# Reordering the end of the level loop and the start of attention: PSUM homes of the last level, the last two rotary steps, and the first score block on PE, ACT and DVE

A Trainium2 kernel in raw Bass, reviewed for correctness before it was run.

## The reference

~~~python
import math
import jax, jax.numpy as jnp
from jax import lax
import numpy as np
D_MODEL = 1024
BATCH = 1
SEQ = 512
DEPTH = 2
DEC_BATCH = 8
DEC_SEQ = 8
PAST_LEN = 4096
PAGE_SIZE = 128
HEAD_DIM = 64
HG_HEADS = 4
HG_DK = 64
HG_DV = 64
ATT_HEADS = 6
GLA_HEADS = 6
GLA_DK = 32
GLA_DV = 64
GLA_GATE_RANK = 16
GLA_TAU = 16.0
MIX_WIDTH = HG_HEADS * HG_DV + ATT_HEADS * HEAD_DIM + GLA_HEADS * GLA_DV
D_FF = 4 * D_MODEL
D_PLE = 256
ROPE_THETA = 500000.0
ROT_FRACTION = 4
DILATED_PATTERNS = ((128, 1), (512, 4), (2048, 16))
MAX_WINDOW = 2048
QUERY_BLOCK = 128
RECUR_CHUNK = 64
EPS = 1e-6
IN_SPLITS = (HG_HEADS * HG_DK, HG_HEADS * HG_DK, HG_HEADS * HG_DV, HG_HEADS * HG_DV,
             ATT_HEADS * HEAD_DIM, ATT_HEADS * HEAD_DIM, ATT_HEADS * HEAD_DIM,
             GLA_HEADS * GLA_DK, GLA_HEADS * GLA_DK, GLA_HEADS * GLA_DV, GLA_GATE_RANK, GLA_HEADS * GLA_DV)
D_IN = sum(IN_SPLITS)
kernel_name = 'hybrid_hgrn2_dilated_gla_decode_step'
def rms_norm(x, w):
    x32 = x.astype(jnp.float32)
    y = x32 * lax.rsqrt(jnp.mean(x32 * x32, axis=-1, keepdims=True) + EPS)
    return (y * w.astype(jnp.float32)).astype(x.dtype)
def partial_rotary(x, pos):
    rd = x.shape[-1] // ROT_FRACTION
    half = rd // 2
    inv = jnp.exp(-math.log(ROPE_THETA) * jnp.arange(half, dtype=jnp.float32) * (2.0 / rd))
    ang = pos[:, None] * inv[None, :]
    cos = jnp.cos(ang)[None, :, None, :]
    sin = jnp.sin(ang)[None, :, None, :]
    x32 = x.astype(jnp.float32)
    x1 = x32[..., :half]
    x2 = x32[..., half:rd]
    out = jnp.concatenate([x1 * cos - x2 * sin, x2 * cos + x1 * sin, x32[..., rd:]], axis=-1)
    return out.astype(x.dtype)
def gated_linear_recurrence(q, k, v, log_f, s0):
    B, T, H, Dk = q.shape
    Dv = v.shape[-1]
    c = min(RECUR_CHUNK, T)
    n = -(-T // c)
    pad = n * c - T
    def prep(a):
        a = jnp.pad(a.astype(jnp.float32), ((0, 0), (0, pad), (0, 0), (0, 0)))
        return jnp.moveaxis(a.reshape(B, n, c, H, a.shape[-1]), 1, 0)
    qs, ks, vs, gs = prep(q), prep(k), prep(v), prep(log_f)
    causal = jnp.tril(jnp.ones((c, c), dtype=bool))[None, :, :, None, None]
    def step(S, blk):
        qc, kc, vc, gc = blk
        b = jnp.cumsum(gc, axis=1)
        o_inter = jnp.einsum('bthk,bhkv->bthv', qc * jnp.exp(b), S)
        diff = b[:, :, None] - b[:, None, :]
        decay = jnp.exp(jnp.where(causal, diff, -jnp.inf))
        A = jnp.einsum('bthk,bshk,btshk->bths', qc, kc, decay)
        o_intra = jnp.einsum('bths,bshv->bthv', A, vc)
        b_last = b[:, -1]
        k_dec = kc * jnp.exp(b_last[:, None] - b)
        S_new = jnp.exp(b_last)[..., None] * S + jnp.einsum('bshk,bshv->bhkv', k_dec, vc)
        return S_new, o_inter + o_intra
    S_T, o = lax.scan(step, s0.astype(jnp.float32), (qs, ks, vs, gs))
    o = jnp.moveaxis(o, 0, 1).reshape(B, n * c, H, Dv)[:, :T]
    return o.astype(v.dtype), S_T.astype(s0.dtype)
def dilated_window_attention(q, k_all, v_all, q_start):
    B, T, H, Dh = q.shape
    bs = QUERY_BLOCK if T % QUERY_BLOCK == 0 else T
    nb = T // bs
    qb = jnp.moveaxis(q.reshape(B, nb, bs, H, Dh), 1, 0)
    scale = Dh ** -0.5
    def block(args):
        bidx, qc = args
        iq = q_start + bidx * bs + jnp.arange(bs)
        q32 = qc.astype(jnp.float32) * scale
        outs, lses = [], []
        for (w, d) in DILATED_PATTERNS:
            n_keys = w // d + 1
            kidx = iq[:, None] - d * jnp.arange(n_keys)[None, :]
            valid = kidx >= 0
            kidx = jnp.maximum(kidx, 0)
            kg = k_all[:, kidx].astype(jnp.float32)
            vg = v_all[:, kidx].astype(jnp.float32)
            s = jnp.einsum('bqhd,bqnhd->bhqn', q32, kg)
            s = jnp.where(valid[None, None], s, -jnp.inf)
            lse = jax.nn.logsumexp(s, axis=-1)
            p = jnp.exp(s - lse[..., None])
            outs.append(jnp.einsum('bhqn,bqnhd->bqhd', p, vg))
            lses.append(lse)
        wts = jax.nn.softmax(jnp.stack(lses, axis=0), axis=0)
        wts = jnp.transpose(wts, (0, 1, 3, 2))[..., None]
        return jnp.sum(wts * jnp.stack(outs, axis=0), axis=0).astype(q.dtype)
    o = lax.map(block, (jnp.arange(nb), qb))
    return jnp.moveaxis(o, 0, 1).reshape(B, T, H, Dh)
def trunk_layer(h, p_i, s_hgrn, s_gla, k_past, v_past, pos_offset, lb,
                norm_pre_mix, w_in, hgrn_norm, attn_norm, gla_w_gate2, gla_b_gate, gla_norm, w_out,
                norm_post_mix, norm_pre_mlp, w_up, w_down, norm_post_mlp, w_ple_gate, w_ple):
    B, T, _ = h.shape
    xn = rms_norm(h, norm_pre_mix)
    proj = xn @ w_in
    split_points = [int(v) for v in np.cumsum(IN_SPLITS)[:-1]]
    hq, hf, hi, hg, aq, ak, av, gq, gk, gv, g_lr, gr = jnp.split(proj, split_points, axis=-1)
    def heads(a, n):
        return a.reshape(B, T, n, -1)
    lb_h = lb.reshape(HG_HEADS, HG_DK)
    f = lb_h + (1.0 - lb_h) * jax.nn.sigmoid(heads(hf, HG_HEADS).astype(jnp.float32))
    o_h, s_hgrn_new = gated_linear_recurrence(heads(hq, HG_HEADS), 1.0 - f, heads(hi, HG_HEADS), jnp.log(f), s_hgrn)
    o_h = rms_norm(o_h, hgrn_norm.reshape(HG_HEADS, HG_DV)) * jax.nn.silu(heads(hg, HG_HEADS))
    pos = jnp.arange(T, dtype=jnp.float32) + pos_offset
    qa = partial_rotary(heads(aq, ATT_HEADS), pos)
    ka = partial_rotary(heads(ak, ATT_HEADS), pos)
    k_all = jnp.concatenate([k_past, ka.astype(k_past.dtype)], axis=1)
    v_all = jnp.concatenate([v_past, heads(av, ATT_HEADS).astype(v_past.dtype)], axis=1)
    o_a = dilated_window_attention(qa, k_all, v_all, k_past.shape[1]).reshape(B, T, -1)
    o_a = rms_norm(o_a, attn_norm)
    L = k_all.shape[1]
    new_len = min(MAX_WINDOW, L)
    k_buf = k_all[:, L - new_len:]
    v_buf = v_all[:, L - new_len:]
    log_a = jax.nn.log_sigmoid((g_lr @ gla_w_gate2 + gla_b_gate).astype(jnp.float32)) / GLA_TAU
    o_g, s_gla_new = gated_linear_recurrence(heads(gq, GLA_HEADS) * (GLA_DK ** -0.5), heads(gk, GLA_HEADS),
                                             heads(gv, GLA_HEADS), heads(log_a, GLA_HEADS), s_gla)
    o_g = rms_norm(o_g, gla_norm.reshape(GLA_HEADS, GLA_DV)) * jax.nn.silu(heads(gr, GLA_HEADS))
    mix = jnp.concatenate([o_h.reshape(B, T, -1), o_a, o_g.reshape(B, T, -1)], axis=-1) @ w_out
    h = h + rms_norm(mix, norm_post_mix)
    u = jnp.square(jax.nn.relu(rms_norm(h, norm_pre_mlp) @ w_up))
    h = h + rms_norm(u @ w_down, norm_post_mlp)
    h = h + jax.nn.sigmoid(h @ w_ple_gate) * (p_i @ w_ple)
    return h, s_hgrn_new, s_gla_new, k_buf, v_buf
def setup_inputs(seed: int = 0) -> dict:
    key = jax.random.key(seed)
    ks = jax.random.split(key, 24)
    f32 = jnp.float32
    win = min(MAX_WINDOW, PAST_LEN)
    def nrm(k, shape, scale):
        return jax.random.normal(k, shape, f32) * scale
    def gain(k, n):
        return 1.0 + 0.1 * jax.random.normal(k, (DEPTH, n), f32)
    return {
        'x_prompt': nrm(ks[0], (BATCH, SEQ, D_MODEL), 1.0),
        'x_sample': nrm(ks[1], (DEC_BATCH, DEC_SEQ, D_MODEL), 1.0),
        'state_hgrn': nrm(ks[2], (DEPTH, DEC_BATCH, HG_HEADS, HG_DK, HG_DV), 0.5),
        'state_gla': nrm(ks[3], (DEPTH, DEC_BATCH, GLA_HEADS, GLA_DK, GLA_DV), 0.5),
        'cache_k': nrm(ks[4], (DEPTH, DEC_BATCH, win, ATT_HEADS, HEAD_DIM), 1.0),
        'cache_v': nrm(ks[5], (DEPTH, DEC_BATCH, win, ATT_HEADS, HEAD_DIM), 1.0),
        'p_prompt': nrm(ks[6], (DEPTH, BATCH, SEQ, D_PLE), 1.0),
        'p_sample': nrm(ks[7], (DEPTH, DEC_BATCH, DEC_SEQ, D_PLE), 1.0),
        'norm_pre_mix': gain(ks[8], D_MODEL),
        'w_in': nrm(ks[9], (DEPTH, D_MODEL, D_IN), D_MODEL ** -0.5),
        'hgrn_lb': nrm(ks[10], (DEPTH, HG_HEADS * HG_DK), 0.5),
        'hgrn_norm': gain(ks[11], HG_HEADS * HG_DV),
        'attn_norm': gain(ks[12], ATT_HEADS * HEAD_DIM),
        'gla_w_gate2': nrm(ks[13], (DEPTH, GLA_GATE_RANK, GLA_HEADS * GLA_DK), GLA_GATE_RANK ** -0.5),
        'gla_b_gate': nrm(ks[14], (DEPTH, GLA_HEADS * GLA_DK), 0.1),
        'gla_norm': gain(ks[15], GLA_HEADS * GLA_DV),
        'w_out': nrm(ks[16], (DEPTH, MIX_WIDTH, D_MODEL), MIX_WIDTH ** -0.5),
        'norm_post_mix': gain(ks[17], D_MODEL),
        'norm_pre_mlp': gain(ks[18], D_MODEL),
        'w_up': nrm(ks[19], (DEPTH, D_MODEL, D_FF), D_MODEL ** -0.5),
        'w_down': nrm(ks[20], (DEPTH, D_FF, D_MODEL), D_FF ** -0.5),
        'norm_post_mlp': gain(ks[21], D_MODEL),
        'w_ple_gate': nrm(ks[22], (DEPTH, D_MODEL, D_MODEL), D_MODEL ** -0.5),
        'w_ple': nrm(ks[23], (DEPTH, D_PLE, D_MODEL), D_PLE ** -0.5),
    }
def reference(x_prompt, x_sample, state_hgrn, state_gla, cache_k, cache_v, p_prompt, p_sample,
              norm_pre_mix, w_in, hgrn_lb, hgrn_norm, attn_norm, gla_w_gate2, gla_b_gate, gla_norm, w_out,
              norm_post_mix, norm_pre_mlp, w_up, w_down, norm_post_mlp, w_ple_gate, w_ple):
    lb_cum = jnp.cumsum(jax.nn.softmax(hgrn_lb.astype(jnp.float32), axis=0), axis=0)
    lower_bounds = lb_cum - lb_cum[0:1]
    bp = x_prompt.shape[0]
    dt = x_prompt.dtype
    zero_hgrn = jnp.zeros((bp, HG_HEADS, HG_DK, HG_DV), dt)
    zero_gla = jnp.zeros((bp, GLA_HEADS, GLA_DK, GLA_DV), dt)
    zero_kv = jnp.zeros((bp, 0, ATT_HEADS, HEAD_DIM), dt)
    hp, hs = x_prompt, x_sample
    hgrn_p, gla_p, kp, vp = [], [], [], []
    hgrn_s, gla_s, ksm, vsm = [], [], [], []
    for i in range(DEPTH):
        w = (norm_pre_mix[i], w_in[i], hgrn_norm[i], attn_norm[i], gla_w_gate2[i], gla_b_gate[i], gla_norm[i],
             w_out[i], norm_post_mix[i], norm_pre_mlp[i], w_up[i], w_down[i], norm_post_mlp[i],
             w_ple_gate[i], w_ple[i])
        hp, sh, sg, kb, vb = trunk_layer(hp, p_prompt[i], zero_hgrn, zero_gla, zero_kv, zero_kv, 0,
                                         lower_bounds[i], *w)
        hgrn_p.append(sh); gla_p.append(sg); kp.append(kb); vp.append(vb)
        hs, sh, sg, kb, vb = trunk_layer(hs, p_sample[i], state_hgrn[i], state_gla[i], cache_k[i], cache_v[i],
                                         PAST_LEN, lower_bounds[i], *w)
        hgrn_s.append(sh); gla_s.append(sg); ksm.append(kb); vsm.append(vb)
    return (hp, hs,
            jnp.stack(hgrn_p), jnp.stack(gla_p), jnp.stack(kp), jnp.stack(vp),
            jnp.stack(hgrn_s), jnp.stack(gla_s), jnp.stack(ksm), jnp.stack(vsm))
_drawn_inputs = setup_inputs
def setup_inputs(seed=0):
    import zlib
    import numpy as np
    out = dict(_drawn_inputs(seed))
    spreads = {}
    factors = {}
    for name, (base, spread) in spreads.items():
        noise = np.random.default_rng([zlib.crc32(name.encode()), seed]).standard_normal(out[name].shape)
        drawn = base * np.exp(spread * noise) if base else spread * noise
        out[name] = __import__('jax').numpy.asarray(drawn.astype(out[name].dtype))
    for name, factor in factors.items():
        out[name] = (out[name] * factor).astype(out[name].dtype)
    return out
~~~

## The kernel before

This version passed the check below.

Parts that the change does not touch are left out, as marked.

~~~python
import math
from contextlib import ExitStack
import numpy as np
import concourse.bass as bass
from concourse import mybir
from concourse.alu_op_type import AluOpType as ALU
F32 = mybir.dt.float32
F32R = mybir.dt.float32r
U32 = mybir.dt.uint32
ACT = mybir.ActivationFunctionType
AX_X = mybir.AxisListType.X
P = 128
D_MODEL, DEPTH = 1024, 2
SEQ, DEC_BATCH, DEC_SEQ = 512, 8, 8
NEW = DEC_BATCH * DEC_SEQ
T = SEQ + NEW
HALF = T // 2
KT = D_MODEL // P
D_FF = 4 * D_MODEL
FT = D_FF // P
PAST, WIN = 4096, 2048
CH = 64
NC = SEQ // CH
TT = SEQ // P
EPS = 1e-6
ROPE_THETA = 500000.0
PATTERNS = ((128, 1), (512, 4), (2048, 16))
NEG = -1e30
KEYS = 1280
KC = KEYS // P
KEPT = WIN - DEC_SEQ
PAIRS = DEC_BATCH // 2
ROUNDS, ACROSS = 3, 4
QCOLS = 96
COLS = KEYS + NEW
# ... lines 36 to 41 left out
PIECES = 2 * ACROSS * ROUNDS
KBUF, VBUF = 9, 9
# ... lines 44 to 47 left out
R_OUT = R_IN2 + len(IN2)
R_PLE = R_OUT + KT
R_UP = R_PLE + 2
KD = 4
CHUNKS = FT // KD
SLOTS = FT // 2
PLAIN = 6
FAST = PLAIN // 2
# ... lines 56 to 60 left out
ENDING = [(CHUNKS - 1, 0), (CHUNKS - 1, 1), (CHUNKS - 1, 2), (CHUNKS - 2, 3), (CHUNKS - 1, 3)]
WORK = [w for s in range(SLOTS) for w in [("up", 2 * s), ("up", 2 * s + 1)] + beside(s)] + ENDING
R_OF = {w: R_UP + i for i, w in enumerate(WORK)}
assert len(R_OF) == 2 * FT
R_GATE = R_UP + len(WORK)
UNITS = R_GATE + KT
RAW = 4
SPLITS = 3
FIRST = 2
SPLIT = list(range(FIRST, R_PLE))
# ... lines 71 to 75 left out
PRODUCTS = [("A11", 0, 0, "B11", 0), ("A12", 0, 1, "B21", 1), ("S1", 1, 0, "T1", 5), ("S2", 1, 1, "T2", 2),
            ("S4", 2, 0, "B22", 3), ("S3", 2, 1, "T3", 4), ("A22", 3, 0, "T4", 6)]
NP = len(PRODUCTS)
T_MADE = ["D1", "T1", "T2", "T3", "T4"]
T_ORDER = ["T1", "T2", "T3", "T4"]
HEADS = 10
HEAD_AT = [(0, 0, 64), (0, 64, 64), (1, 0, 64), (1, 64, 64)] + \
          [(2, 32 * j, 32) for j in range(4)] + [(3, 0, 32), (3, 32, 32)]
GROUPS = [(0, 2), (1, 3), (4, 8), (5, 9), (6,), (7,)]
SLOT = {h: i for i, h in enumerate([h for g in GROUPS for h in g])}
FIRST_SLOT = [sum(len(g) for g in GROUPS[:i]) for i in range(len(GROUPS))]
LEVELS = [0, 1, 2, 4, 8, 16, 32]
SMALL = [l for l, h in enumerate(LEVELS) if 2 * h <= DEC_SEQ]
LIN = (["sum_pre", "hf0", "hf1", "gq1", "hq0", "z0", "z1", "hq1", "gq0", "gk0", "gk1"]
# ... lines 90 to 93 left out
Q = {name: i for i, name in enumerate(LIN)}
assert len(Q) == len(LIN)
LAST = 3
BESIDE = [[(c, 2 * q + e) for c, q in beside(s) for e in range(2)] for s in range(SLOTS)]
WHOLE = [(CHUNKS - 1, n) for n in range(KT - LAST)]
HALVES = [(CHUNKS - 1, n) for n in range(KT - LAST, KT)]
SIDE = [f"ple{n}" for n in range(KT)] + [f"down{c}{n}" for s in BESIDE for c, n in s] \
    + [f"down{c}{n}" for c, n in WHOLE + HALVES]
D = {name: i for i, name in enumerate(SIDE)}
def chunk_before(c, n):
    return max(b for b in range(c) if f"down{b}{n}" in D)
NORMS = ["sum_pre", "sum_att", "sum_mix", "sum_mlp", "sum_down"]
TOGETHER = 3
BEHIND = (0, 1, 3)
APART = ("gq1", "out1", "up2", "gate2")
FIRST_STEPS = [[(0, 0), (0, 1), (0, 2), (0, 3), (1, 0), (0, 4), (1, 1), (0, 5), (2, 0), (1, 2), (0, 6), (2, 1), (1, 3),
# ... lines 110 to 112 left out
SUM_AT = [17, 12]
VS_AT = 14
XORDER = [0, 1, 5, 6, 7, 2, 3, 4]
EARLY, AHEAD = 5, 2
OI_ZERO, AT_ZERO, QB_ZERO = 1, 2, 3
# ... lines 118 to 123 left out
C_IDENT, C_ONES, C_HEADSUM, C_ROT = 0, P, 2 * P, 3 * P
C_COS = 4 * P
C_SIN = C_COS + T
C_BIAS = C_SIN + T
C_MASK = C_BIAS + 4 * P
C_BATCH = C_MASK + len(LEVELS) * CH
C_SBIAS = C_BATCH + DEC_BATCH
C_NBIAS = C_SBIAS + KEYS
C_SCALE = C_NBIAS + ROUNDS * NEW
C_EPS = C_SCALE + 1
C_END = C_EPS + 1
C_RESET = C_END
W_PRE, W_MIX, W_MLP, W_DOWN, W_O = 0, 8, 16, 24, 32
W_B = 40
W_LB = 42
W_FLAG = 46
W_G2 = 47
W_END = W_G2 + 2 * P
# ... lines 142 to 203 left out
def build(nc, x_t, consts, params, w_first, p_t, s0_in, w_units, ck, cv,
          y_out, kp_out, kn_out, vp_out, vn_out, ck_out, cv_out, sp_out, ss_out):
    with ExitStack() as ctx:
        def sb(name, cols):
            return ctx.enter_context(nc.sbuf_tensor(name, [P, cols], F32))
        sems = []
        def sem(name):
            sems.append(ctx.enter_context(nc.semaphore(name)))
# ... lines 212 to 226 left out
        H = h_sb[:, :].rearrange("p (k t) -> p k t", k=KT)
        X = x_sb[:, :].rearrange("p (k t) -> p k t", k=KT)
        PT_IN = pt_sb[:, :].rearrange("p (k t) -> p k t", k=2)
        EBL = ebl_sb[:, :].rearrange("p (r c) -> p r c", r=4)
        IDENT, ONES = con[:, C_IDENT:C_IDENT + P], con[:, C_ONES:C_ONES + P]
        HEADSUM, ROT = con[:, C_HEADSUM:C_HEADSUM + P], con[:, C_ROT:C_ROT + P]
        COS, SIN = con[:, C_COS:C_COS + T], con[:, C_SIN:C_SIN + T]
        EPS_C = con[:, C_EPS:C_EPS + 1]
        NMAX, SUM, REC = small[:, 0:4], small[:, 4:8], small[:, 8:12]
        NMAXS, SUMS, RECS = small[:, 12:15], small[:, 15:16], small[:, 16:18]
        LB, OMLB, LBT = small[:, 20:22], small[:, 22:24], small[:, 24:32]
        RSTOK, RSP = small[:, 32:32 + TT + 2], rsp_sb[:, :]
        pair = [ctx.enter_context(nc.psum_tensor(f"pair{i}", [P, 2, 512], F32)) for i in range(4)]
        bank = [pair[i // 2][:, i % 2] for i in range(8)]
        def home(name):
            return pair[3 if name in ("sum_pre", "z1") else 2 if name in APART or name == "z0" else Q[name] % 2]
        s_con, s_rest = ctx.enter_context(nc.semaphore("s_con")), ctx.enter_context(nc.semaphore("s_rest"))
        s_x = [ctx.enter_context(nc.semaphore(f"s_x{i}")) for i in range(KT // 2)]
        sq_pre, acc_pre = ctx.enter_context(nc.semaphore("sq_pre")), ctx.enter_context(nc.semaphore("acc_pre"))
        xn_hi, xn_split = ctx.enter_context(nc.semaphore("xn_hi")), ctx.enter_context(nc.semaphore("xn_split"))
        w0_hi, w0_split = ctx.enter_context(nc.semaphore("w0_hi")), ctx.enter_context(nc.semaphore("w0_split"))
        s_table = ctx.enter_context(nc.semaphore("s_table"))
        s_par0 = ctx.enter_context(nc.semaphore("s_par0"))
        w_landed = [ctx.enter_context(nc.semaphore(f"w_landed{i}")) for i in range(RAW)]
        copied = ctx.enter_context(nc.semaphore("copied"))
# ... lines 252 to 352 left out
        arena = mixer.enter_context(nc.sbuf_tensor("arena", [P, 16640], F32))
        tail_at = here()
        tail = mixer.enter_context(nc.sbuf_tensor("tail", [P, 12544], F32))
        more_at = here()
        more_sb = mixer.enter_context(nc.sbuf_tensor("more", [P, 4096], F32))
# ... lines 358 to 360 left out
        NH, NL = (v[:, :].rearrange("p (k t) -> p k t", k=KT) for v in (xnh_sb, xnl_sb))
        pack_sb = part_at("sample_part", tail_at + 4 * (25024 - 16640), KT * P)
        PACK = pack_sb[:, :].rearrange("p (k a t) -> p a k t", k=KT, a=2)
        win_sb = [part_at(f"win_part{i}", at_, 2048) for i, at_ in
                  enumerate((more_at, more_at + 8192, tail_at + 4 * 3200, arena_at + 4 * 12032, arena_at + 4 * 14080))]
        X_FIRST = arena[:, 4608:4608 + KT * T].rearrange("p (k t) -> p k t", k=KT)
        SQ_FIRST = tail[:, 5248:5248 + KT * T].rearrange("p (k t) -> p k t", k=KT)
# ... lines 368 to 404 left out
        WARM = arena[:, 4 * T:4 * T + P + HALF]
# ... lines 406 to 435 left out
        for layer in range(DEPTH):
# ... lines 437 to 451 left out
            XPLACE = {k: n for n, k in enumerate(XORDER)}
            XLPLACE = {k: (n + 1) % KT for n, k in enumerate(XORDER)}
            wah_sb, wal_sb = parts("w_ahead_hi_part", h_at, AHEAD * 1024), parts("w_ahead_lo_part", h_at + 4 * AHEAD * 1024, AHEAD * 1024)
            OH, OL = tiles(xh_sb), tiles(xl_sb)
            I_OUT = SPLIT.index(R_OUT)
            I_UP = I_OUT + KT
# ... lines 458 to 464 left out
            V = area(4608, 5 * 1024, 5)
            B = area(9728, 4 * T, 4)
            LV = [area(12032, 4 * T, 4), area(14336, 4 * T, 4)]
            KDT = area(16640, 5 * 512, 5)
            RESET = area(16640, T)
            AT = area(16640, HEADS * 4 * CH).rearrange("p (s c t) -> p s c t", s=HEADS, c=4)
            ATS = area(19200, HEADS * CH, HEADS)
            OI = area(19840, 5 * T, 5)
            QI = area(22720, 4 * T, 4)
            SC = area(25024, NC * 256).rearrange("p (c r v) -> p c r v", c=NC, r=4)
            S0 = area(27072, DEC_BATCH * 256).rearrange("p (b r v) -> p b r v", b=DEC_BATCH, r=4)
            VX = [LV[1][:, i:i + 1, 0:512] for i in range(4)]
            ROTQK = area(22720, 6 * T, 6)
            GATES = area(26176, 5 * T, 5)
            proj = {}
            for i, n in enumerate(IN2):
                proj[n] = PT_IN[:, i] if i < 2 else LV[0][:, i - 2] if i < 5 else ROTQK[:, i - 5]
            proj.update({"hf0": K4[:, 0], "hf1": K4[:, 1], "gq1": Q4[:, 3], "hq0": Q4[:, 0], "hq1": Q4[:, 1],
                         "gq0": Q4[:, 2], "gk0": K4[:, 2], "gk1": K4[:, 3]})
            XH, XL = NH, NL
# ... lines 485 to 492 left out
            SQO = [X[:, 2 + i] for i in range(3)] + [PT_IN[:, i] for i in range(2)]
            KB = [v[:, i * KEYS:(i + 1) * KEYS] for v in (arena, more_sb, h_sb) for i in range(3)]
            VB = [area(o + i * KEYS, KEYS, KC) for o in (9728, 16640) for i in range(3)] + \
# ... lines 496 to 502 left out
            PTB = area(13568, 11 * P, 11)
            PTP = [area(14976, 512), area(21824, 512)]
            ROTMP = [PT_IN[:, i] for i in range(2)]
            QB = area(15648, DEC_BATCH * QCOLS).rearrange("p (b c m) -> p b c m", b=DEC_BATCH, c=3)
            SMP = [V[:, i, 0:512] for i in range(4)]
            SMS = area(20480, COLS)
            OS = [area(3840 + 256 * i, 256) for i in range(2)]
            SQA = area(26176, 3 * T, 3)
            RSA = area(26176 + 3 * T, T)
            O_NORMS = (1, 1, 2, 2, 4)
            COUPLES = [(c, qt) for c in range(3) for qt in reversed(range(TT))]
            NU = 2 * len(COUPLES)
            def taken(l):
                return CH if l == 0 else CH // 2
            def late(v, l):
                return v if l == 0 else v.rearrange("p (b a e) -> p b a e", a=2, e=LEVELS[l])[:, :, 1]
            def split(v, l):
                return v if l == 0 else v.rearrange("p (b e) -> p b e", e=LEVELS[l])
            def width(i):
                return (COUPLES[i // 2][1] + 1) * P
            def raw(r):
# ... lines 524 to 528 left out
            def _(sp):
# ... lines 530 to 549 left out
                def load_values(n):
# ... lines 551 to 554 left out
                    sp.dma_start(VB[v_slot(n)].rearrange("p k n -> p (k n)"), of_layer(cv)[at_:at_ + KEYS, :]
                                 .rearrange("(p k) n -> p (k n)", p=P)).then_inc(*up(v_landed[v_slot(n)], 16))
                sp.wait_ge(*at(lv_ready, len(LEVELS) - 1))
                for n in range(3):
                    load_keys(n)
                sp.wait_ge(*at(lin_mm, Q[IN2[-1]] + 1))
                for n in range(3, 9):
                    load_keys(n)
                sp.wait_ge(*at(lv_mm, len(LEVELS) * len(GROUPS)))
                for n in range(3):
                    load_values(n)
# ... lines 566 to 583 left out
                for r in range(R_OUT + AHEAD, R_OUT + RAW):
                    load(sp, r)
                sp.wait_ge(*at(rot_ready, 6))
                qk = area(22720, 6 * T, 6)
                sp.dma_start(of_layer(kp_out).rearrange("p (c t) -> p c t", c=3), qk[:, 3:6, 0:SEQ]).then_inc(*up(kv_out, 16))
# ... lines 589 to 598 left out
            def _(pool):
# ... lines 600 to 624 left out
                ins.then_inc(*up(gate_ready, 1))
                pool.wait_ge(*at(lv_mm, (len(LEVELS) - 1) * len(GROUPS)))
                nc.gpsimd.memset(area(15648, DEC_BATCH * QCOLS), 0.0).then_inc(*up(zeroed, 1))
                pool.wait_ge(*at(zeroed, QB_ZERO))
                pool.wait_ge(*at(rot_ready, 3))
                for c in range(3):
                    for hp in range(2):
# ... lines 632 to 637 left out
            def _(pe):
# ... lines 639 to 840 left out
                project(4, 24)
                def partners(i):
                    pe.wait_ge(*at(lin_ev, Q[IN2[5 + i]] + 1))
                    if i == 0:
                        pe.wait_ge(*at(ls_ev, len(SMALL) * len(GROUPS)))
# ... lines 846 to 850 left out
                    mm.then_inc(*up(rot_mm, 1))
                gi = si = 0
                for l in range(len(LEVELS)):
                    if l == 0:
                        pe.wait_ge(*at(in_ev, HEADS // 2))
                        pe.wait_ge(*at(us_ev, 4))
                        kq = (K4, Q4)
                    else:
                        pe.wait_ge(*at(lv_ready, l))
                        kq = (LV[l % 2], LV[l % 2])
                    for first in range(0, len(GROUPS), 2):
                        if l >= 4 and first >= 2:
                            partners(2 * (l - 4) + first // 4)
                        if first >= 2 and l < len(LEVELS) - 1:
                            project(5 + l, *((0, 18) if first == 2 else (18, 33)))
                        if gi >= 2:
                            pe.wait_ge(*at(lv_ev, gi))
                        couple, n_heads = GROUPS[first:first + 2], len(GROUPS[first])
                        for i in range(n_heads):
                            for c2 in range(TT):
                                for g, heads in enumerate(couple):
                                    r, row, n = HEAD_AT[heads[i]]
                                    w = taken(l)
                                    for o in (0, 64):
                                        t = slice((2 * c2 * CH) + o, (2 * c2 + 1) * CH + o)
                                        out = bank[4 + g][o:o + 64, (4 * i + c2) * w:(4 * i + c2 + 1) * w]
                                        mm = nc.tensor.matmul(split(out, l), kq[0][row:row + n, r, t],
                                                              late(kq[1][row:row + n, r, t], l), start=True, stop=True)
                                    if i == n_heads - 1 and c2 == TT - 1:
                                        mm.then_inc(*up(lv_mm, 1))
                        gi += 2
                        if l in SMALL:
                            if si >= 2:
                                pe.wait_ge(*at(ls_ev, si))
                            for i in range(n_heads):
                                for g, heads in enumerate(couple):
                                    r, row, n = HEAD_AT[heads[i]]
                                    w = taken(l)
                                    mm = nc.tensor.matmul(split(bank[6 + g][0:NEW, i * w:(i + 1) * w], l), kq[0][row:row + n, r, SEQ:T],
                                                          late(kq[1][row:row + n, r, SEQ:T], l), start=True, stop=True)
                                    if i == n_heads - 1:
                                        mm.then_inc(*up(ls_mm, 1))
                            si += 2
                    if l < len(LEVELS) - 1:
                        project(5 + l, 33)
                for t in range(5):
                    ev, od = bank[4 + 2 * (t % 2)], bank[5 + 2 * (t % 2)]
                    if t == 0:
                        pe.wait_ge(*at(lv_ev, gi))
                        pe.wait_ge(*at(ls_ev, si))
                        pe.wait_ge(*at(rot_ev, 6))
                    if t >= 2:
                        pe.wait_ge(*at(o_ready, t - 1))
                    for h in (2 * t, 2 * t + 1):
                        o = 64 * (h % 2)
                        nc.tensor.matmul(ev[o:o + 64, TT * CH:(TT + 1) * CH],
                                         V[0:NEW, TT, v_cols(h):v_cols(h) + 64], ATS[0:NEW, SLOT[h], :],
# ... lines 908 to 925 left out
                                              start=True, stop=True)
                    mm.then_inc(*up(so_mm_h, 1))
                def scores(u):
                    c, qt = COUPLES[u]
                    if u == 0:
                        pe.wait_ge(*at(o_ready, 5))
                    else:
                        pe.wait_ge(*at(ps_max, 2 * u))
                    for hp in range(2):
                        rows = slice(64 * hp, 64 * hp + 64)
                        nc.tensor.matmul(bank[4 + hp][:, 0:(qt + 1) * P], ROTQK[rows, c, qt * P:(qt + 1) * P],
                                         ROTQK[rows, 3 + c, 0:(qt + 1) * P], start=True, stop=True).then_inc(*up(ps_mm, 1))
                def turn(i):
# ... lines 939 to 946 left out
                def weigh(u):
                    c, qt = COUPLES[u]
                    pe.wait_ge(*at(pt_ev, 2 * u + 2))
                    if qt == TT - 1 and c >= 1:
                        pe.wait_ge(*at(pv_ev, c))
                    for kt in range(qt + 1):
# ... lines 953 to 959 left out
                def s_scores(r, j):
                    if r == 0 and j == 0:
                        pe.wait_ge(*at(qb_ready, 12))
                        pe.wait_ge(*at(rot_ready, 6))
                        pe.wait_ge(*at(rot_ev, 6))
                    elif j == 0:
                        pe.wait_ge(*at(sp_ev, r))
                        if r >= 2:
                            pe.wait_ge(*at(so_ev, r - 1))
                    if j == 0:
                        for i in range(2):
                            for t in range(ACROSS):
                                p, c = combination(r, t)
                                nc.tensor.matmul(bank[2][32 * t:32 * t + 32, 256:256 + NEW], QB[:, 2 * p + i, c, :],
                                                 ROTQK[:, 3 + c, SEQ:T], start=i == 0, stop=i == 1)
                    first = (2 * r + j) * ACROSS
                    for t in range(ACROSS):
                        pe.wait_ge(*at(k_landed[(first + t) % KBUF], 16 * ((first + t) // KBUF + 1)))
                    for n, (lo, w) in enumerate(((0, 512), (512, 512), (1024, 256))):
                        for t in range(ACROSS):
                            b, c = piece(first + t)
                            mm = nc.tensor.matmul(bank[n][32 * t:32 * t + 32, 0:w], QB[:, b, c, :],
                                                  KB[(first + t) % KBUF][:, lo:lo + w], start=j == 0, stop=j == 1)
                    mm.then_inc(*up(ss_mm, 1))
                def s_turn(r):
# ... lines 985 to 991 left out
                def s_weigh(r, j):
                    if j == 0:
                        pe.wait_ge(*at(sp_ev, r + 1))
                    first = (2 * r + j) * ACROSS
                    for t in range(ACROSS):
                        pe.wait_ge(*at(v_landed[v_slot(first + t)], 16 * v_turn(first + t)))
                    for k in range(KC):
                        for t in range(ACROSS):
                            nc.tensor.matmul(bank[3][32 * t:32 * t + 32, P * j:P * j + P], PTB[:, k, 32 * t:32 * t + 32],
                                             VB[v_slot(first + t)][:, k, :], start=k == 0, stop=False)
                    for t in range(ACROSS):
                        c = combination(r, t)[1]
# ... lines 1004 to 1009 left out
                    if r + 1 < ROUNDS:
                        pe.wait_ge(*at(ss_max, r + 2))
                    for j in range(2):
                        mm = nc.tensor.transpose(bank[1][:, P * j:P * j + P], OS[r % 2][:, P * j:P * j + P], IDENT)
                    mm.then_inc(*up(st_mm, 1))
                sum_o(0)
                s_scores(0, 0)
                sum_o(1)
                s_scores(0, 1)
                sum_o(2)
                scores(0)
                sum_o(3)
                sum_o(4)
                for u in range(len(COUPLES)):
                    p, slot = divmod(u, ACROSS)
                    if u >= 1:
                        weigh(u - 1)
                    turn(2 * u)
                    if u + 1 < len(COUPLES):
                        scores(u + 1)
                    turn(2 * u + 1)
                    if slot == 0:
                        if p >= 1:
                            s_back(p - 1)
                        s_turn(p)
                    elif slot == 1:
                        s_weigh(p, 0)
                    elif slot == 2:
                        if p + 1 < ROUNDS:
                            s_scores(p + 1, 0)
# ... lines 1040 to 1044 left out
                def out_steps(u, n):
# ... lines 1046 to 1048 left out
                    for half in range(2):
                        out, t = home(name)[:, half, 0:HALF], slice(half * HALF, (half + 1) * HALF)
                        nc.tensor.matmul(out, wh[:, cols], OH[:, XPLACE[k], t], start=n == 0, stop=False)
                        nc.tensor.matmul(out, wh[:, cols], OL[:, XLPLACE[k], t], start=False, stop=False)
# ... lines 1053 to 1066 left out
            def _(act):
                st = Steps(act, act_steps, up, at)
                A = nc.scalar.activation
                def two(ap):
                    return ap.rearrange("p (a t) -> p a t", a=2)
                def evac(name, dst, func=ACT.Copy, **kw):
                    act.wait_ge(*at(lin_mm, Q[name] + 1))
                    A(two(dst), home(name)[:, :, 0:HALF], func, **kw).then_inc(*up(lin_ev, 1))
                def leading(dst, src, done):
                    return A(dst, src, ACT.Copy).then_inc(*up(done, 1))
# ... lines 1077 to 1097 left out
                act.wait_ge(*at(lin_mm, Q["sum_pre"] + 1))
                A(RSTOK, home("sum_pre")[:, 1, HALF:HALF + TT + 2], ACT.Ln, scale=1.0 / D_MODEL, bias=EPS_C).then_inc(*up(rst_ln, 1))
                A(two(RSP), home("sum_pre")[:, :, 0:HALF], ACT.Ln, scale=1.0 / D_MODEL, bias=EPS_C).then_inc(*up(lin_ev, 1))
                act.wait_ge(*at(lin_ev, Q["sum_pre"] + 1))
                A(RSP, RSP, ACT.Exp, scale=-0.5).then_inc(*up(rs_ready, 1))
# ... lines 1103 to 1183 left out
                act.wait_ge(*at(st_out, 32))
                act.wait_ge(*at(lin_ev, Q[IN2[4]] + 1))
                A(GATES[:, 2:5], LV[0][:, 0:3], ACT.Sigmoid).then_inc(*up(gate_sig, 1))
                A(GATES[:, 0:2], PT_IN, ACT.Sigmoid).then_inc(*up(gate_sig, 1))
                nc.scalar.preload_act_table_set("natural_log_exp_and_others")
                def partner(i):
# ... lines 1190 to 1192 left out
                    else:
                        act.wait_ge(*at(rot_ready, i - 1))
                    A(two(ROTMP[i % 2]), pair[3][:, :, 0:HALF], ACT.Copy).then_inc(*up(rot_ev, 1))
                for l in range(len(LEVELS)):
                    if 1 <= l < len(LEVELS) - 1:
                        decays(l + 1)
                    if l >= 4:
                        partner(2 * l - 8)
                        partner(2 * l - 7)
                    if l < len(LEVELS) - 1:
                        evac(IN2[5 + l], proj[IN2[5 + l]])
                    if R_IN2 + 7 + l < R_OUT:
                        split_w(R_IN2 + 7 + l)
                xo = [0, 1, 5, 6, 7]
                act.wait_ge(*at(lin_mm, Q[IN2[-1]] + 1))
                for i in range(5):
                    act.wait_ge(*at(o_ready, i + 1))
                    A(SQO[i], X[:, xo[i]], ACT.Square).then_inc(*up(sqo, 1))
                def ln_o(i):
                    act.wait_ge(*at(so_mm_h, i + 1))
                    A(two(SQO[i]), pair[3][:, :, 0:HALF], ACT.Ln, scale=1.0 / 64, bias=EPS_C).then_inc(*up(so_read, 1))
# ... lines 1214 to 1232 left out
                    A(PTB[:, 8:KC].rearrange("p k m -> p (k m)"), bank[0][:, 0:2 * P], ACT.Copy)
                    A(PTB[0:NEW, KC], bank[0][0:NEW, 2 * P:3 * P], ACT.Copy).then_inc(*up(sp_ev, 1))
                def s_outputs(p):
                    act.wait_ge(*at(so_mm, 2 * p + 2))
                    act.wait_ge(*at(ss_p, p + 1))
                    A(OS[p % 2], bank[3][:, 0:256], ACT.Copy, scale=RECS[:, p % 2:p % 2 + 1]).then_inc(*up(os_ev, 1))
                for i in range(3):
                    ln_o(i)
                p_exp(0)
                p_exp(1)
                ln_o(3)
                ln_o(4)
                s_exp(0)
                for u in range(len(COUPLES)):
                    p, slot = divmod(u, ACROSS)
                    p_turned(2 * u)
                    if slot == 0 and p >= 1:
                        p_out(p - 1)
                        s_outputs(p - 1)
# ... lines 1252 to 1259 left out
                    for i in range(2 * u, min(2 * u + 2, 5)):
                        A(SQO[i], SQO[i], ACT.Exp, scale=-0.5).then_inc(*up(rso_ready, 1))
                    if slot == 3 and p + 1 < ROUNDS:
                        s_exp(p + 1)
                    if u == 8:
# ... lines 1265 to 1282 left out
            def _(dve):
# ... lines 1284 to 1377 left out
                add_low(1)
                dve.wait_ge(*at(lin_ev, Q[IN2[0]]))
                evac(IN2[0])
                split_w(18)
# ... lines 1382 to 1408 left out
                def diff(l):
                    h, v = LEVELS[l], LV[l % 2]
                    if l == 2:
                        dve.wait_ge(*at(gate_ready, 1))
# ... lines 1413 to 1416 left out
                def scale(l):
                    h, v = LEVELS[l], LV[l % 2]
                    dve.wait_ge(*at(lv_exp, l))
                    d0, d1 = blocks(v, h, 0)[0], blocks(v, h, 1)[0]
                    n = st.mark(tt_(d0, d0, blocks(K4, h, 0)[0], ALU.mult))
                    st.after(n)
                    tt_(d1, d1, blocks(Q4, h, 1)[0], ALU.mult).then_inc(*up(lv_ready, 1))
                def rotate(i):
                    dve.wait_ge(*at(tab_ready, 1))
                    dve.wait_ge(*at(rot_ev, i + 1))
                    n = st.mark(tt_(ROTMP[i % 2], ROTMP[i % 2], SIN, ALU.mult))
                    n = st.mark(tt_(ROTQK[:, i], ROTQK[:, i], COS, ALU.mult))
                    st.after(n)
                    tt_(ROTQK[:, i], ROTQK[:, i], ROTMP[i % 2], ALU.add).then_inc(*up(rot_ready, 1))
                gi = si = 0
                def pick_from(l, dst, mask, count, src):
                    if l == 0:
                        dst, src = (v.rearrange("p (x t) -> p x t", t=CH) for v in (dst, src))
                        return nc.vector.copy_predicated(dst, mask.rearrange("p (x t) -> p x t", x=1).to_broadcast(list(dst.shape)), src)
                    e = LEVELS[l]
                    b = CH // 2 // e
                    dst = dst.rearrange("p (x b a e) -> p x b a e", x=count, a=2, e=e)[:, :, :, 1]
                    mask = mask.rearrange("p (x b a e) -> p x b a e", x=1, a=2, e=e)[:, :, :, 1].to_broadcast([src.shape[0], count, b, e])
                    return nc.vector.copy_predicated(dst, mask, src.rearrange("p (x b e) -> p x b e", b=b, e=e))
                def pick(l, couple):
                    nonlocal gi, si
                    mask = con[:, C_MASK + CH * l:C_MASK + CH * (l + 1)].bitcast(U32)
                    for g in (2 * couple, 2 * couple + 1):
                        n, s = len(GROUPS[g]), FIRST_SLOT[g]
                        dve.wait_ge(*at(lv_mm, gi + 1))
                        pick_from(l, AT[:, s:s + n].rearrange("p s c t -> p (s c t)"), mask, 4 * n,
                                  bank[4 + gi % 2][:, 0:4 * n * taken(l)]).then_inc(*up(lv_ev, 1))
                        gi += 1
                        if l in SMALL:
                            dve.wait_ge(*at(ls_mm, si + 1))
                            pick_from(l, ATS[0:NEW, s:s + n].rearrange("p s t -> p (s t)"), mask[0:NEW], n,
                                      bank[6 + si % 2][0:NEW, 0:n * taken(l)]).then_inc(*up(ls_ev, 1))
                            si += 1
                dve.wait_ge(*at(kdt_mm, TT + 1))
                dve.wait_ge(*at(us_mm, HEADS))
                diff(1)
                evac(IN2[4])
                split_w(22)
                dve.wait_ge(*at(zeroed, AT_ZERO))
                for l in range(len(LEVELS)):
                    pick(l, 0)
                    if l >= 1 and 22 + l < R_OUT:
                        split_w(22 + l)
                    if l + 1 < len(LEVELS):
                        scale(l + 1)
                    pick(l, 1)
                    if l >= 4:
                        rotate(2 * l - 8)
                    pick(l, 2)
                    if l + 2 < len(LEVELS):
                        diff(l + 2)
                    if l >= 4:
                        rotate(2 * l - 7)
                xo = [0, 1, 5, 6, 7]
                dve.wait_ge(*at(in_ev, HEADS // 2))
                dve.wait_ge(*at(zeroed, OI_ZERO))
                for t in range(5):
                    dve.wait_ge(*at(ia_mm, t + 1))
                    x = X[:, xo[t]]
                    for par_ in range(2):
                        o3 = x[:, 0:SEQ].rearrange("p (c a s) -> p a c s", a=2, s=CH)[:, par_]
                        i3 = OI[:, t, 0:SEQ].rearrange("p (c a s) -> p a c s", a=2, s=CH)[:, par_]
                        n = st.mark(tt_(o3, i3, bank[4 + 2 * (t % 2) + par_][:, 0:4 * CH].rearrange("p (c s) -> p c s", s=CH), ALU.add))
                    tt_(x[:, SEQ:T], OI[:, t, SEQ:T], bank[4 + 2 * (t % 2)][:, 4 * CH:5 * CH], ALU.add).then_inc(*up(o_ready, 1))
                def o_norm(i):
                    x = X[:, xo[i]]
                    dve.wait_ge(*at(rso_ready, i + 1))
                    st.step(stt(x, x, par[:, W_O + xo[i]:W_O + xo[i] + 1], SQO[i], ALU.mult, ALU.mult))
                    tt_(x, x, GATES[:, i], ALU.mult).then_inc(*up(gate_ready, 1))
                def low(out, scored, bias, before, least):
                    return nc.vector.tensor_tensor_reduce(out=out, in0=scored, in1=bias, scale=-0.125, scalar=before,
                                                          op0=ALU.add, op1=ALU.min, accum_out=least)
                def p_max(i):
# ... lines 1495 to 1498 left out
                    low(SMP[i % 4][:, 0:width(i)], bank[4 + i % 2][:, 0:width(i)],
                        con[:, C_BIAS + (3 - qt) * P:C_BIAS + 4 * P], -NEG * 100, NMAX[:, i % 4:i % 4 + 1]).then_inc(*up(ps_max, 1))
                def p_norm(i):
                    sm = SMP[i % 4][:, 0:width(i)]
                    dve.wait_ge(*at(ps_exp, i + 1))
# ... lines 1504 to 1521 left out
                def s_out(r):
                    dve.wait_ge(*at(st_mm, r + 1))
                    turned = bank[1][:, 0:2 * (P + 16)].rearrange("p (j s) -> p j s", j=2)
                    for p in range(PAIRS):
                        ts = [t for t in range(ACROSS) if combination(r, t)[0] == p]
                        if not ts:
                            continue
                        c, t0, n = combination(r, ts[0])[1], ts[0], len(ts)
# ... lines 1530 to 1533 left out
                            ins = nc.vector.tensor_copy(dst, src[:, t0:t0 + n, :, 8 * hp:8 * hp + 8])
                            if ts[-1] < ACROSS - 1 or hp == 0:
                                st.mark(ins)
                    ins.then_inc(*up(so_ev, 1))
                p_max(0)
                p_max(1)
                s_max(0)
                dve.wait_ge(*at(gate_ready, 2))
                for u in range(len(COUPLES)):
                    p, slot = divmod(u, ACROSS)
                    p_norm(2 * u)
                    p_norm(2 * u + 1)
                    if slot == 1 and p >= 1:
                        s_out(p - 1)
                    if slot == 3 and p + 1 < ROUNDS:
                        s_max(p + 1)
                    if u in O_NORMS[0::2]:
                        o_norm(O_NORMS.index(u))
# ... lines 1552 to 1582 left out
            XH, XL, UH, UL, Y = (tiles(v) for v in (xh_sb, xl_sb, uh_sb, ul_sb, y_sb))
            tmp = tmp_sb[:, :].rearrange("p (k t) -> p k t", k=4)
            TMP, ACC, RS = [tmp[:, 0], tmp[:, 1]], tmp[:, 2], tmp[:, 3]
            SQN = [ACC, RS]
            PL = [X[:, k] for k in range(KT)]
            U1, U3 = ACC[:, 0:HALF], ACC[:, HALF:T]
            I_GATE = SPLIT.index(R_GATE)
            NT = KD * HALF
            spare_at = arena_at + 4 * (24576 + 4 * T)
            T_AT = {"T1": (x_at, x_at + 4 * NT), "T2": (x_at + 8 * NT, x_at + 12 * NT), "T3": (pt_at, spare_at)}
            def quarters(v):
                return v[:, :].rearrange("p (k t) -> p k t", k=KD)
            TH = {t: quarters(parts(f"{t.lower()}_hi_part", w[0], NT)) for t, w in T_AT.items()}
            TL = {t: quarters(parts(f"{t.lower()}_lo_part", w[1], NT)) for t, w in T_AT.items()}
            TF = {t: quarters(nc.alloc_sbuf_tensor_at(f"{t.lower()}_sum{layer}", [P, NT], F32, offset=w[1])) for t, w in T_AT.items()}
# ... lines 1598 to 1659 left out
            def _(pe):
# ... lines 1661 to 1755 left out
                def product(s, m):
# ... lines 1757 to 1769 left out
                    mm.then_inc(*up(prod_mm, 1))
                def down_half(out, c, n, half, first=True, last=True):
                    i = SPLIT.index(R_OF[c, n // 2])
                    pe.wait_ge(*at(w_split, i + 1))
# ... lines 1774 to 1861 left out
            def _(act):
                A = nc.scalar.activation
# ... lines 1864 to 1996 left out
                def rstd_half(half, read, done):
                    A(part(RS, half), home("sum_down")[:, half, 0:HALF], ACT.Ln, scale=1.0 / D_MODEL, bias=EPS_C).then_inc(*up(read[0], 1))
                    act.wait_ge(*at(*read))
                    A(part(RS, half), part(RS, half), ACT.Exp, scale=-0.5).then_inc(*up(done, 1))
# ... lines 2001 to 2031 left out
                for k in range(KT):
# ... lines 2033 to 2035 left out
                    act.wait_ge(*at(lin_mm, Q[name] + 1))
                    A(two(TMP[k % 2]), home(name)[:, :, 0:HALF], ACT.Sigmoid).then_inc(*up(lin_ev, 1))
                    if k >= 1:
                        split_w(I_GATE + k + SPLITS)
# ... lines 2040 to 2046 left out
            def _(dve):
# ... lines 2048 to 2107 left out
                def rectified(g):
                    if g >= 2:
                        dve.wait_ge(*at(u_split, g - 1))
                    dve.wait_ge(*at(lin_mm, Q[f"up{g}"] + 1))
                    stt(two(TMP[g % 2]), home(f"up{g}")[:, :, 0:HALF], 0.0, two(RS), ALU.max, ALU.mult).then_inc(*up(lin_ev, 1))
                def t_product(t, tiles_, tokens, less):
                    for n, k in enumerate(tiles_):
# ... lines 2115 to 2304 left out
IN_SPLITS = (256, 256, 256, 256, 384, 384, 384, 192, 192, 384, 16, 384)
IN_NAMES = ("hq", "hf", "hi", "hg", "aq", "ak", "av", "gq", "gk", "gv", "lr", "gr")
def kernel(**inputs):
# ... lines 2308 to 2399 left out
    args = {k: nc.dram_tensor(k, v.shape, F32, kind="ExternalInput").ap() for k, v in arrays.items()}
    args.update({k: nc.dram_tensor(k, s, F32, kind="ExternalOutput").ap() for k, s in outs.items()})
# ... lines 2402 to 2428 left out
~~~

## The change

The change shortens the hand-over from the chunked recurrence to attention. At the last level the middle couple of head groups goes into the idle PSUM pair of `IN2[9]`, so PE need not wait for DVE to empty banks 4 and 5. The last two rotary partners and rotations move later: `rotate(4)` follows the last pick and `rotate(5)` follows the five output additions. The first score block then starts right after `sum_o(0)`, because it needs only four rotated tiles, and its exponent and normalisation move ahead of the remaining norm work.

~~~diff
--- before.py
+++ after.py
@@ -513,8 +513,12 @@
             COUPLES = [(c, qt) for c in range(3) for qt in reversed(range(TT))]
             NU = 2 * len(COUPLES)
             def taken(l):
                 return CH if l == 0 else CH // 2
+            def level_bank(l, g):
+                if l == len(LEVELS) - 1 and g // 2 == 1:
+                    return home(IN2[9])[:, g % 2]
+                return bank[4 + g % 2]
             def late(v, l):
                 return v if l == 0 else v.rearrange("p (b a e) -> p b a e", a=2, e=LEVELS[l])[:, :, 1]
             def split(v, l):
                 return v if l == 0 else v.rearrange("p (b e) -> p b e", e=LEVELS[l])
@@ -858,13 +862,21 @@
                     else:
                         pe.wait_ge(*at(lv_ready, l))
                         kq = (LV[l % 2], LV[l % 2])
                     for first in range(0, len(GROUPS), 2):
-                        if l >= 4 and first >= 2:
+                        last = l == len(LEVELS) - 1
+                        if l >= 4 and first >= 2 and not last:
                             partners(2 * (l - 4) + first // 4)
-                        if first >= 2 and l < len(LEVELS) - 1:
+                        if last and first == 4:
+                            partners(4)
+                        if first >= 2 and not last:
                             project(5 + l, *((0, 18) if first == 2 else (18, 33)))
-                        if gi >= 2:
+                        if last and first >= 2:
+                            if first == 2:
+                                pe.wait_ge(*at(lin_ev, Q[IN2[9]] + 1))
+                            else:
+                                pe.wait_ge(*at(lv_ev, gi - 2))
+                        elif gi >= 2:
                             pe.wait_ge(*at(lv_ev, gi))
                         couple, n_heads = GROUPS[first:first + 2], len(GROUPS[first])
                         for i in range(n_heads):
                             for c2 in range(TT):
@@ -872,9 +884,9 @@
                                     r, row, n = HEAD_AT[heads[i]]
                                     w = taken(l)
                                     for o in (0, 64):
                                         t = slice((2 * c2 * CH) + o, (2 * c2 + 1) * CH + o)
-                                        out = bank[4 + g][o:o + 64, (4 * i + c2) * w:(4 * i + c2 + 1) * w]
+                                        out = level_bank(l, first + g)[o:o + 64, (4 * i + c2) * w:(4 * i + c2 + 1) * w]
                                         mm = nc.tensor.matmul(split(out, l), kq[0][row:row + n, r, t],
                                                               late(kq[1][row:row + n, r, t], l), start=True, stop=True)
                                     if i == n_heads - 1 and c2 == TT - 1:
                                         mm.then_inc(*up(lv_mm, 1))
@@ -892,13 +904,16 @@
                                         mm.then_inc(*up(ls_mm, 1))
                             si += 2
                     if l < len(LEVELS) - 1:
                         project(5 + l, 33)
+                    else:
+                        partners(5)
                 for t in range(5):
                     ev, od = bank[4 + 2 * (t % 2)], bank[5 + 2 * (t % 2)]
                     if t == 0:
                         pe.wait_ge(*at(lv_ev, gi))
                         pe.wait_ge(*at(ls_ev, si))
+                    if t == 1:
                         pe.wait_ge(*at(rot_ev, 6))
                     if t >= 2:
                         pe.wait_ge(*at(o_ready, t - 1))
                     for h in (2 * t, 2 * t + 1):
@@ -928,8 +943,9 @@
                 def scores(u):
                     c, qt = COUPLES[u]
                     if u == 0:
                         pe.wait_ge(*at(o_ready, 5))
+                        pe.wait_ge(*at(rot_ready, 4))
                     else:
                         pe.wait_ge(*at(ps_max, 2 * u))
                     for hp in range(2):
                         rows = slice(64 * hp, 64 * hp + 64)
@@ -1012,13 +1028,13 @@
                     for j in range(2):
                         mm = nc.tensor.transpose(bank[1][:, P * j:P * j + P], OS[r % 2][:, P * j:P * j + P], IDENT)
                     mm.then_inc(*up(st_mm, 1))
                 sum_o(0)
+                scores(0)
                 s_scores(0, 0)
                 sum_o(1)
                 s_scores(0, 1)
                 sum_o(2)
-                scores(0)
                 sum_o(3)
                 sum_o(4)
                 for u in range(len(COUPLES)):
                     p, slot = divmod(u, ACROSS)
@@ -1235,14 +1251,13 @@
                 def s_outputs(p):
                     act.wait_ge(*at(so_mm, 2 * p + 2))
                     act.wait_ge(*at(ss_p, p + 1))
                     A(OS[p % 2], bank[3][:, 0:256], ACT.Copy, scale=RECS[:, p % 2:p % 2 + 1]).then_inc(*up(os_ev, 1))
-                for i in range(3):
-                    ln_o(i)
+                ln_o(0)
                 p_exp(0)
                 p_exp(1)
-                ln_o(3)
-                ln_o(4)
+                for i in range(1, 5):
+                    ln_o(i)
                 s_exp(0)
                 for u in range(len(COUPLES)):
                     p, slot = divmod(u, ACROSS)
                     p_turned(2 * u)
@@ -1444,9 +1459,9 @@
                     for g in (2 * couple, 2 * couple + 1):
                         n, s = len(GROUPS[g]), FIRST_SLOT[g]
                         dve.wait_ge(*at(lv_mm, gi + 1))
                         pick_from(l, AT[:, s:s + n].rearrange("p s c t -> p (s c t)"), mask, 4 * n,
-                                  bank[4 + gi % 2][:, 0:4 * n * taken(l)]).then_inc(*up(lv_ev, 1))
+                                  level_bank(l, g)[:, 0:4 * n * taken(l)]).then_inc(*up(lv_ev, 1))
                         gi += 1
                         if l in SMALL:
                             dve.wait_ge(*at(ls_mm, si + 1))
                             pick_from(l, ATS[0:NEW, s:s + n].rearrange("p s t -> p (s t)"), mask[0:NEW], n,
@@ -1464,15 +1479,16 @@
                         split_w(22 + l)
                     if l + 1 < len(LEVELS):
                         scale(l + 1)
                     pick(l, 1)
-                    if l >= 4:
+                    if 4 <= l < len(LEVELS) - 1:
                         rotate(2 * l - 8)
                     pick(l, 2)
                     if l + 2 < len(LEVELS):
                         diff(l + 2)
-                    if l >= 4:
+                    if 4 <= l < len(LEVELS) - 1:
                         rotate(2 * l - 7)
+                rotate(4)
                 xo = [0, 1, 5, 6, 7]
                 dve.wait_ge(*at(in_ev, HEADS // 2))
                 dve.wait_ge(*at(zeroed, OI_ZERO))
                 for t in range(5):
@@ -1482,8 +1498,9 @@
                         o3 = x[:, 0:SEQ].rearrange("p (c a s) -> p a c s", a=2, s=CH)[:, par_]
                         i3 = OI[:, t, 0:SEQ].rearrange("p (c a s) -> p a c s", a=2, s=CH)[:, par_]
                         n = st.mark(tt_(o3, i3, bank[4 + 2 * (t % 2) + par_][:, 0:4 * CH].rearrange("p (c s) -> p c s", s=CH), ALU.add))
                     tt_(x[:, SEQ:T], OI[:, t, SEQ:T], bank[4 + 2 * (t % 2)][:, 4 * CH:5 * CH], ALU.add).then_inc(*up(o_ready, 1))
+                rotate(5)
                 def o_norm(i):
                     x = X[:, xo[i]]
                     dve.wait_ge(*at(rso_ready, i + 1))
                     st.step(stt(x, x, par[:, W_O + xo[i]:W_O + xo[i] + 1], SQO[i], ALU.mult, ALU.mult))
@@ -1536,14 +1553,17 @@
                                 st.mark(ins)
                     ins.then_inc(*up(so_ev, 1))
                 p_max(0)
                 p_max(1)
+                p_norm(0)
+                p_norm(1)
                 s_max(0)
                 dve.wait_ge(*at(gate_ready, 2))
                 for u in range(len(COUPLES)):
                     p, slot = divmod(u, ACROSS)
-                    p_norm(2 * u)
-                    p_norm(2 * u + 1)
+                    if u >= 1:
+                        p_norm(2 * u)
+                        p_norm(2 * u + 1)
                     if slot == 1 and p >= 1:
                         s_out(p - 1)
                     if slot == 3 and p + 1 < ROUNDS:
                         s_max(p + 1)
~~~

## The check

The check is the build for the chip, then a run in the instruction-level simulator with its race detector on. The run must end, and the outputs must be finite and agree with the reference within bounds. The ways it can end:

A. it passes
B. a data race: two accesses to the same memory (SBUF, PSUM or DRAM) that nothing orders, a PSUM bank conflict among them
C. a semaphore race: a wait that different increments can meet, or an increment or clear that is not ordered with a wait and can change what the wait sees
D. deadlock or hang: instructions wait on each other for ever, whether the build finds the cycle, the simulator stops, or the run times out
E. NaN or inf turns up in an output or on the way
F. wrong values: finite, but they differ from the reference by more than the check allows
G. a read of memory that was never written or still holds another tile's data, or an access out of bounds
H. the build refuses the kernel: no space, an operand or instruction that the hardware rules do not allow, or a check of the builder such as low-precision accumulation
I. the chip stops the program with an error

## The review, before the run

**Last-level banks.** At l = 6, `level_bank` sends groups 2 and 3 to `home(IN2[9])`, which is pair 0 or 1. The previous user of that pair is the `IN2[9]` projection. PE waits `at(lin_ev, Q[IN2[9]] + 1)`, and `IN2[10]` has the other parity, so the pair is free.
- Each group needs at most 2·4·32 = 256 columns, which fits a bank.
- PE indexes with `first + g` and DVE with `g`, so both pick the same bank.
- The next shown writer of pairs 0 and 1 is `s_scores`, behind `lv_ev` = 42. Safe.

**`lv_ev` counts.** There are six groups per level.
- At l = 6, first = 0, `gi` is 36 and PE waits for 36.
- At first = 4, `gi` is 40 and PE waits for 38. That covers groups 36 and 37, the last users of banks 4 and 5. Safe.
- t = 0 still waits for all 42.

**Pair 3 and the partners.** `partners(4)` and `partners(5)` keep their order. ACT's `partner(5)` needs `rot_ready` ≥ 4, which `rotate(3)` gives at l = 5. The `rot_ev` 6 wait moves to t = 1, the first use of banks 6 and 7; t = 0 uses 4 and 5. Safe.

**First scores.** `scores(0)` is couple (0, 3) and reads `ROTQK` tiles 0 and 3, so `rot_ready` 4 is enough. `o_ready` 5 frees banks 4 and 5. `s_scores(0, 0)` still waits `rot_ready` 6.

**Deadlock.** `p_exp(0)` needs `p_max(0)`, which needs `scores(0)`, which needs `sum_o(0)`. ACT issues all five squares first, then `ln_o(0)`. DVE reaches `s_max(0)` only after `p_norm(0)` and `p_norm(1)`, which need exponents already unblocked. `rotate(5)` needs `rot_ev` 6, which PE and ACT deliver without it. No cycle appears in the visible code.

**Rotary scratch.** This place deserves the least trust. The scratch is `ROTMP = [PT_IN[:, i] for i in range(2)]`, so `rotate(5)` works in `ROTMP[1]`, which is `PT_IN[:, 1]`. The output-norm scratch is `SQO = [X[:, 2 + i] for i in range(3)] + [PT_IN[:, i] for i in range(2)]`, so `SQO[4]` is the same 576 columns.

ACT fills it with `act.wait_ge(*at(o_ready, i + 1))` followed by `A(SQO[i], X[:, xo[i]], ACT.Square)`. For i = 4 the gate is `o_ready` = 5.

Before the change both rotations preceded the additions on DVE, so each `o_ready` increment came after them and protected the scratch. Now DVE issues the t = 4 addition, which raises `o_ready` to 5, and only then `rotate(5)`. That call multiplies `ROTMP[1]` by `SIN` in place and adds it into `ROTQK[:, 5]`.

ACT's last visible wait on `rot_ready` is the value 4 in `partner(5)`; none asks for 6 before the square. Apart from its wait on DVE's own steps, `rotate(5)` waits only `tab_ready` and `rot_ev` 6, both older than the square. So ACT's write of `PT_IN[:, 1]` is unordered with DVE's read and write of it.

The Trainium skill's "Trainium Architecture — The Big Picture" says engines run in parallel and are ordered only through semaphores. The same event, `o_ready` = 5, releases both sides, so they are likely to overlap in time too. The last key tile and the fifth norm's squares could both be damaged, but the race detector should object before any comparison.

`rotate(4)` shares `PT_IN[:, 0]` with `SQO[3]`, but it stays ahead of the additions on DVE, so `o_ready` 4 still covers it.

**Other.** Every shown consumer of `ROTQK[:, 5]` waits `rot_ready` 6 (`kp_out`, `s_scores`) or follows such a wait on PE. Shapes and dtypes are unchanged.

A 2%, B 92%, C 1%, D 2%, E 0.5%, F 1.5%, G 0.5%, H 0.4%, I 0.1%
Forecast: B.

## The result

The version failed with a data race.

~~~text
RaceCondition: Single-core race (core 0)
WRITE(pt) without proper synchronization with prior op WRITE(pt) which is DVE instruction #226, but this WRITE is only synchronized with DVE instructions through #225.
Prior Instruction I-4235 : DVE TensorTensor wait:S[rot_ev]>=6 out=[dt.float32@pt_set+576:[[1152, 128], [1, 576]]] in=[dt.float32@pt_set+576:[[1152, 128], [1, 576]], dt.float32@con_set+1088:[[4106, 128], [1, 576]]] op=AluOpType.mult  update:S[dve_steps_m]++1
Current Instruction I-3622 : ACT Activation wait:S[o_ready]>=5 out=[dt.float32@pt_set+576:[[1152, 128], [1, 576]]] in=[dt.float32@x_set+4032:[[4608, 128], [1, 576]], 0, 1, 0] func=ActivationFunctionType.Square  update:S[sqo]++1
~~~

## The repair

A later version passed the same check. Against the failing version:

~~~diff
--- before.py
+++ after.py
@@ -1217,18 +1217,20 @@
                         partner(2 * l - 7)
                     if l < len(LEVELS) - 1:
                         evac(IN2[5 + l], proj[IN2[5 + l]])
                     if R_IN2 + 7 + l < R_OUT:
                         split_w(R_IN2 + 7 + l)
                 xo = [0, 1, 5, 6, 7]
                 act.wait_ge(*at(lin_mm, Q[IN2[-1]] + 1))
                 for i in range(5):
                     act.wait_ge(*at(o_ready, i + 1))
+                    if i == 4:
+                        act.wait_ge(*at(rot_ready, 6))
                     A(SQO[i], X[:, xo[i]], ACT.Square).then_inc(*up(sqo, 1))
                 def ln_o(i):
                     act.wait_ge(*at(so_mm_h, i + 1))
                     A(two(SQO[i]), pair[3][:, :, 0:HALF], ACT.Ln, scale=1.0 / 64, bias=EPS_C).then_inc(*up(so_read, 1))
                 def p_exp(i):
                     act.wait_ge(*at(ps_max, i + 1))
                     sm = SMP[i % 4][:, 0:width(i)]
                     A(sm, sm, ACT.Exp, scale=-1.0, bias=NMAX[:, i % 4:i % 4 + 1],
                       accum_out=SUM[:, i % 4:i % 4 + 1]).then_inc(*up(ps_exp, 1))
~~~

## Why

**The fault.** The change moves the last rotary step on DVE behind the five output additions. `rotate(5)` now follows the loop whose last instruction ends in `.then_inc(*up(o_ready, 1))`. Its first instruction is `tt_(ROTMP[i % 2], ROTMP[i % 2], SIN, ALU.mult)`, with `ROTMP[1]` equal to `PT_IN[:, 1]`.

ACT uses the same columns as scratch for the output norm. `SQO` has five entries, and the last two are `[PT_IN[:, i] for i in range(2)]`, so `SQO[4]` is `PT_IN[:, 1]`. The square that fills it waits at `act.wait_ge(*at(o_ready, i + 1))`, which is 5 for i = 4; the `lin_mm` wait in front of the loop says nothing about `rotate(5)`.

In the earlier version `rotate(4)` and `rotate(5)` ran inside the level loop, ahead of the additions. An `o_ready` increment therefore implied that both rotations had come before it in DVE order. That implied ordering was what protected the scratch, and no line stated it.

**The message matches.**
- The prior instruction writes `pt_set+576`, which is the second tile of T = 576 columns. It reads `con_set+1088`, which is `C_SIN` = 512 + 576. It waits `S[rot_ev]>=6`, so it is the first multiply of `rotate(5)`.
- The current instruction is a Square into `pt_set+576` from `x_set+4032`. 4032 is 7·576, and `xo[4]` is 7. It waits `S[o_ready]>=5`.
- The detector says the write is ordered only through DVE instruction #225, while the multiply is #226. The code puts nothing but waits between the t = 4 addition and that multiply, so #225 is most likely that addition.

The message names two writes. The same lack of order covers the last instruction of `rotate(5)`, which reads `ROTMP[1]` when it adds it into `ROTQK[:, 5]`.

**The repair.** Two lines are added before the square: `if i == 4:` and `act.wait_ge(*at(rot_ready, 6))`. The sixth `rot_ready` increment comes from the final addition of `rotate(5)`, which follows both multiplies and is itself the last reader of `ROTMP[1]`. Once it has completed, the scratch has neither a pending write nor a pending read. This is a real ordering and not a silenced check, and the repaired version passed.

The square of i = 3 needs no such wait. It writes `PT_IN[:, 0]`, which `rotate(4)` uses, and `rotate(4)` still precedes the additions.

The new wait adds no cycle. DVE reaches `rotate(5)` after the additions and needs `rot_ev` 6. ACT's `partner(5)` supplies that, and it stands earlier than the squares in ACT's code. The repair has no other lines. The new PSUM homes, the `lv_ev` waits and the moved score block stay as they were.

**Not settled.** No run shows what values the unordered version would have produced. The cost of the wait is not shown either: the fifth square stands before `ln_o(0)` in ACT's code, so `ln_o(0)` now also comes after `rotate(5)`.

## On a chip

Probably yes: by the code, nothing on the chip would hold ACT's Square back from `PT_IN[:, 1]` while DVE still multiplies and adds from it, so the last key tile or the fifth norm's squares could be wrong without any error. "Trainium Architecture — The Big Picture" in the Trainium skill says that the engines run in parallel and that unsynchronised access to the same memory is a real hazard. No run on a chip is shown, so whether values would in fact change is not run.

## The review in hindsight

The review was right, in both letter and place. The deciding step was to resolve two names to one address: `ROTMP[1]` and `SQO[4]` are both `PT_IN[:, 1]`. It then asked what orders their users after the move, and found that ACT waits for `o_ready` 5 while `rotate(5)` comes after the instruction that raises it. It also separated the safe sibling, `rotate(4)` with `SQO[3]`, and the repaired version leaves that square without a new wait.

One phrase was loose: "The same event, `o_ready` = 5, releases both sides". DVE does not wait on `o_ready`; it simply runs on past the addition that signals it. The conclusion does not depend on that phrase.

The parts it closed as safe, among them the last-level banks, the `lv_ev` counts and the moved score block, are unchanged in the repaired version that passed.

## What to carry to other kernels

When an instruction is moved behind a semaphore increment on its own engine, list every waiter on that increment and ask which of them relied on the moved instruction being finished. Resolve scratch names to their addresses first, because the protection of two aliases of one tile may rest on program order that no wait states. Check that the new wait covers both the last read and the last write of the scratch by the other engine; here the sixth `rot_ready` covers both.
